# A change to a kernel

A Trainium2 kernel in raw Bass. Each change is traced through the code before it is run; then its result is given, and at the end why.

## The inputs

From the reference program:

~~~python
D_MODEL = 1024
BATCH = 1
SEQ = 512
DEPTH = 2
CHUNK = 64
Q_BLOCK = 128
HEAD_DIM = 64
A_HEADS = D_MODEL // HEAD_DIM
A_KV_HEADS = 4
IDX_HEADS = 8
IDX_DIM = 64
TOPK_MAX = 256
B_HEADS = D_MODEL // HEAD_DIM
D_FF = 4 * D_MODEL
ROPE_THETA = 10000.0
EPS = 1e-6
N_A = DEPTH // 2
N_B = DEPTH - N_A
A_Q = A_HEADS * HEAD_DIM
A_KV = A_KV_HEADS * HEAD_DIM
A_QI = IDX_HEADS * IDX_DIM
A_IN = A_Q + 2 * A_KV + A_QI + IDX_DIM + IDX_HEADS
A_SPLITS = [A_Q, A_Q + A_KV, A_Q + 2 * A_KV, A_Q + 2 * A_KV + A_QI, A_Q + 2 * A_KV + A_QI + IDX_DIM]
B_QK = B_HEADS * HEAD_DIM
B_KV_IN = 2 * B_QK + B_HEADS
N_MIXERS = 2
N_ATTN_LAYERS = (DEPTH + N_MIXERS - 1) // N_MIXERS
N_GMLP_LAYERS = DEPTH // N_MIXERS
N_HEADS = D_MODEL // HEAD_DIM
N_KV_HEADS = N_HEADS // 4
KV_GROUP = N_HEADS // N_KV_HEADS
Q_WIDTH = N_HEADS * HEAD_DIM
KV_WIDTH = N_KV_HEADS * HEAD_DIM
QKV_WIDTH = Q_WIDTH + 2 * KV_WIDTH
ROPE_PAIRS_AXIS = HEAD_DIM // 4
GRID_W = 64
GMLP_FFN = 6 * D_MODEL
N_MOD = 6
def setup_inputs(seed=0):
    out = dict(first_inputs(seed))
    for name, value in second_inputs(seed + 1).items():
        if name != "x":
            out[name + "_2"] = value
    return out
def setup_inputs(seed=0):
    import zlib
    import numpy as np
    out = dict(_drawn_inputs(seed))
    spreads = {}
    factors = {'g_attn_a': 3.299,
     'g_kv': 8.0,
     'g_attn_b': 8.0,
     'g_mlp': 4.682,
     'g_final': 5.289,
     'norm1_g_2': 2.997,
     'attn_q_norm_g_2': 8.0,
     'attn_k_norm_g_2': 8.0,
     'gmlp_b_in_2': 63.414,
     'gmlp_ln_g_2': 40.637,
     'gmlp_ln_b_2': 200.0,
     'gmlp_b_s_2': 43.427,
     'norm2_g_2': 8.0}
    for name, (base, spread) in spreads.items():
        noise = np.random.default_rng([zlib.crc32(name.encode()), seed]).standard_normal(out[name].shape)
        drawn = base * np.exp(spread * noise) if base else spread * noise
        out[name] = __import__('jax').numpy.asarray(drawn.astype(out[name].dtype))
    for name, factor in factors.items():
        out[name] = (out[name] * factor).astype(out[name].dtype)
    return out
~~~

## The kernel

This version passes the check below. Parts that the changes do not touch are left out, as marked.

~~~python
from contextlib import ExitStack
import numpy as np
import concourse.bass as bass
from concourse import mybir
ALU = mybir.AluOpType
ACT_F = mybir.ActivationFunctionType
F32 = mybir.dt.float32
F32R = mybir.dt.float32r
P = 128
S = 512
D = 1024
NT = S // P
KC = D // P
UC = 256
# ... lines 15 to 19 left out
MLP_ORDER = (("u", 0), ("u", 1), ("d", 0), ("u", 2), ("d", 1), ("u", 3), ("d", 2), ("d", 3))
class Gemm:
    def __init__(self, unit, tile, widths, by_token):
        self.unit, self.tile, self.widths, self.by_token = unit, tile, widths, by_token
# ... lines 24 to 28 left out
        self.end = tile + self.tiles
def gemm_table():
# ... lines 31 to 38 left out
    table, unit, tile, ends = {}, 0, 2 * NT, []
    for name, cols, by_token in order:
        g = table[name] = Gemm(unit, tile, [min(UC, cols - c) for c in range(0, cols, UC)], by_token)
# ... lines 42 to 44 left out
        unit += len(g.widths)
    return table, ends
GEMM, UNIT_END = gemm_table()
LAST_TILE = GEMM["m3d3"].end
# ... lines 49 to 54 stand in the diff
    shared = sum(x in SHARED for x in before)
    return KC * len(before), KC * len(before) - 3 * shared, 3 * shared
def low_parts(f, c):
    _, dve, pool = fill_base(f)
    if f not in SHARED:
        return dve + c + 1, pool
    return dve + c + 1 - (c + 2) // 3, pool + (c + 2) // 3
def square_base(e):
    n = EVENTS.index(e)
    extra = int(n > EVENTS.index("m1"))
# ... lines 65 to 71 left out
    def wait_ge(self, sem, value):
        if self.met.get(sem.name, 0) < value:
            self.met[sem.name] = value
            self.engine.wait_ge(sem, value)
# ... lines 76 to 78 left out
def body(nc, ctx, t, consts, out):
    def sem(name):
        return ctx.enter_context(nc.semaphore(name))
    def sb(name, shape, dt=F32, stack=ctx):
        return stack.enter_context(nc.sbuf_tensor(name, shape, dt))
    bank = [ctx.enter_context(nc.psum_tensor(f"bank{i}", [P, 512], F32)) for i in range(8)]
    def fill_up():
        at = -(-nc.sbuf_base // 32) * 32
# ... lines 87 to 91 left out
    HT = sb("HT", [P, KC, S])
    Xhi, Xlo = sb("Xhi", [P, KC, S], F32R), sb("Xlo", [P, KC, S], F32R)
    raw = [sb(f"raw{i}", [P, KC, UC]) for i in range(2)]
    whi = [sb(f"whi{i}", [P, KC, UC], F32R) for i in range(2)]
    wlo = [sb(f"wlo{i}", [P, KC, UC], F32R) for i in range(2)]
    tmp = [sb(f"tmp{i}", [P, S]) for i in range(4)]
    held = [sb(f"held{i}", [P, S]) for i in range(3)]
    rstd = sb("rstd", [P, S])
# ... lines 100 to 112 left out
    VEC, row, vec_rows = {}, 0, []
    for names, src in (
        (("g_attn_a",), t["g_attn_a"][0]), (("g_kv",), t["g_kv"]), (("g_attn_b",), t["g_attn_b"][0]),
        (("g_mlp0", "g_mlp1"), t["g_mlp"]), (("g_final",), t["g_final"]), (("n1_0", "n1_1"), t["norm1_g_2"]),
        (("n2_0", "n2_1"), t["norm2_g_2"]), (("c",), t["c_2"][0]), (("b_in",), t["gmlp_b_in_2"][0, 0:3072]),
    ):
# ... lines 119 to 124 left out
    for name, src in (("qg", t["attn_q_norm_g_2"]), ("kg", t["attn_k_norm_g_2"])):
        for half in range(2):
            vec_rows.append((R1[row:row + 1, 64 * half:64 * half + 64], src))
        VEC[name] = V1[:, row:row + 1]
# ... lines 129 to 148 left out
    Hhi, Hlo, ada, gained = [], [], [], None
    with ExitStack() as region:
        Hhi = [sb(f"Hhi{i}", [P, KC, S], F32R, region) for i in range(2)]
        Hlo = [sb(f"Hlo{i}", [P, KC, S], F32R, region) for i in range(2)]
        ada = [sb(f"ada{i}", [P, KC, UC], F32, region) for i in range(2)]
        gained = sb("gained", [P, S], F32, region)
    with ExitStack() as region:
        QB, KB, VB = sb("QB", [P, KC, S], F32, region), sb("KB", [P, KC, S], F32, region), sb("VB", [P, NT, D], F32, region)
# ... lines 157 to 180 left out
    ident_in, gain_in, vec_in, const_in, rope_in = (sem(n) for n in ("ident_in", "gain_in", "vec_in", "const_in", "rope_in"))
    x_in = [sem(f"x_in{i}") for i in range(NT)]
    raw_in = [sem(f"raw_in{i}") for i in range(2)]
    ada_in = [sem(f"ada_in{i}") for i in range(2)]
    tsum_in, rowa_in, bs_in, ln_in = (sem(n) for n in ("tsum_in", "rowa_in", "bs_in", "ln_in"))
    ws_in = [sem(f"ws_in{i}") for i in range(2)]
    out_done = sem("out_done")
    hi_done, lo_done, ada_step, ada_sum, mod_set, gain_set = (
        sem(n) for n in ("hi_done", "lo_done", "ada_step", "ada_sum", "mod_set", "gain_set"))
    tile_done, copied, h_set = sem("tile_done"), sem("copied"), sem("h_set")
    half_done = sem("half_done")
# ... lines 192 to 197 stand in the diff
    held_in, rot_full, rot_sin, rot_cos, rot_sum, rot_sump, key_copy, wi_full, wi_set = (
        sem(n) for n in ("held_in", "rot_full", "rot_sin", "rot_cos", "rot_sum", "rot_sump", "key_copy", "wi_full", "wi_set"))
    idx_full, idx_relu, idx_acc, idx_wt, idx_add, sel_step = (sem(n) for n in ("idx_full", "idx_relu", "idx_acc", "idx_wt", "idx_add", "sel_step"))
    sc_full, sc_out, ex_done, rc_done, pn_dve, pn_pool, tr_full, tr_act, tr_dve, pv_done = (
        sem(n) for n in ("sc_full", "sc_out", "ex_done", "rc_done", "pn_dve", "pn_pool", "tr_full", "tr_act", "tr_dve", "pv_done"))
    c_set, f_full, f_in, lf_act, lf_dve, cs_full, cq_set, ck_set, mh_set = (
        sem(n) for n in ("c_set", "f_full", "f_in", "lf_act", "lf_dve", "cs_full", "cq_set", "ck_set", "mh_set"))
    up_q, h_hi, up_r, h_lo = (sem(n) for n in ("up_q", "h_hi", "up_r", "h_lo"))
    hn_full, hn_root, hn_rec, hn_out, qn_sum, qn_root, qn_set = (
        sem(n) for n in ("hn_full", "hn_root", "hn_rec", "hn_out", "qn_sum", "qn_root", "qn_set"))
    z_root, z_recip, z_rows = (sem(n) for n in ("z_root", "z_recip", "z_rows"))
    gv_add, gv_act, gv_stat, gv_root, vn_act, vn_dve, ws_full, ws_set, ln_full, sum_full, side_set = (
        sem(n) for n in ("gv_add", "gv_act", "gv_stat", "gv_root", "vn_act", "vn_dve", "ws_full", "ws_set", "ln_full", "sum_full", "side_set"))
    gu_in, mix_full, mix_r, mix_q, y_hi, y_lo, o_act, o_dve, o_full = (
        sem(n) for n in ("gu_in", "mix_full", "mix_r", "mix_q", "y_hi", "y_lo", "o_act", "o_dve", "o_full"))
    ada_after = {GEMM[f"m{m}u0"].unit + 2 + i: 24 * m + i for m in range(2) for i in range(24)}
    def unit_source(u):
        name = max((g for g in GEMM if GEMM[g].unit <= u), key=lambda g: GEMM[g].unit)
        i = u - GEMM[name].unit
        k, at, r0 = GEMM[name].widths[i], UC * i, 0
        if name[0] == "m":
            m, g = int(name[1]), int(name[3])
            up, down = (t["w_up"], t["w_down"]) if m < 2 else (t["mlp_w_in_2"], t["mlp_w_out_2"])
            w = (up if name[2] == "u" else down)[m % 2]
            at, r0 = (at + g * D, 0) if name[2] == "u" else (at, g * D)
        elif name[:2] == "gu":
            w, at = t["gmlp_w_in_2"][0], at + int(name[2]) * D
# ... lines 225 to 234 left out
        if GEMM[name].by_token == 2:
            at, r0 = at - UC * (i % 2), r0 + D // 2 * (i % 2)
            return w[r0:r0 + D // 2, at:at + 2 * UC].rearrange("(c p) n -> p c n", p=P), k
        return w[r0:r0 + D, at:at + k].rearrange("(c p) n -> p c n", p=P), k
    def freed_table():
        table, n = [], {"copied": 4, "h_set": 4, "held_in": 0, "up_q": 0, "gv_add": 0, "gu_in": 0}
        sems = {"copied": copied, "h_set": h_set, "held_in": held_in, "up_q": up_q, "gv_add": gv_add, "gu_in": gu_in}
        table += [(h_set if c % 2 else copied, c // 2 + 1) for c in range(KC)]
        for name, gm in GEMM.items():
# ... lines 244 to 248 left out
            if name[0] == "g":
                by = "gv_add" if name == "gv" else "gu_in" if name[1] == "u" else "h_set"
            if name == "oc":
                n["h_set"] += KC
# ... lines 253 to 256 left out
    HALVES = [g.unit + i for g in GEMM.values() if g.by_token == 2 for i in range(0, len(g.widths), 2)]
    def by_rows(x):
        return x[:].rearrange("p (c h) n -> p c (h n)", h=2)
# ... lines 260 to 265 stand in the diff
        return S if a == "c" else (i + 1) * P
    def turned_by(a, r):
        return 48 * ATT[a] + r - r // 4, 16 * ATT[a] + r // 4 + 1
    def mix_parts(j):
        first, last = (P * j) // 192, (P * j + P - 1) // 192
        return [(0, P, first)] if first == last else [(0, 64, first), (64, 64, last)]
# ... lines 272 to 278 left out
    ROT_C = {15 + n: what for n, what in enumerate((("q", 0), ("q", 1), ("k", 0), ("q", 2), ("k", 1), ("q", 3), ("q", 4), ("q", 5), ("q", 6), ("q", 7)))}
    ROT_C_AT = {what: r for r, what in ROT_C.items()}
    def rotated(r):
        if r < 15:
            return held[r % 3]
# ... lines 284 to 289 stand in the diff
    def tensor_program(pe):
        pe_until = Until(pe)
        def wait_unit_half(u, half):
            pe_until.wait_ge(lo_done, 2 * u + half + 1)
        def wait_chunk(f, c):
            dve, pool = low_parts(f, c)
            pe_until.wait_ge(x_lo, dve)
            if pool and f in SHARED:
                pe_until.wait_ge(x_lop, pool)
        def wait_high(f, c):
            pe_until.wait_ge(x_hi, fill_base(f)[0] + c + 1)
# ... lines 301 to 331 stand in the diff
                    rows = min(P, gm.widths[i] - j)
                    g = gm.tile + o
                    b = bank[g % 4]
                    wait_bank(g)
                    for c in range(KC):
                        if j == 0 and c % 4 == 0:
                            wait_unit_half(u, c // 4)
                        if o == 0:
                            chunk(c)
                        pe.matmul(b[0:rows, :], whi[s][:, c, j:j + rows], hi[:, c, :], start=(c == 0), stop=False)
                        pe.matmul(b[0:rows, :], whi[s][:, c, j:j + rows], lo[:, c, :], start=False, stop=False)
                        m = pe.matmul(b[0:rows, :], wlo[s][:, c, j:j + rows], hi[:, c, :], start=False, stop=(c == KC - 1))
                    m.then_inc(tile_done, 1)
                    if after:
                        after(o)
                    o += 1
        def tm(name, chunk, after=None):
# ... lines 349 to 368 left out
        def tm_wide(name, chunk, after=None, first=None):
            gm = GEMM[name]
            if first:
                s = gm.unit % 2
                hi, lo = by_rows(whi[s]), by_rows(wlo[s])
# ... lines 374 to 386 left out
            for i in range(int(first is not None), len(gm.widths)):
                u, half = gm.unit + i, i % 2
                s = u % 2
                hi, lo = by_rows(whi[s]), by_rows(wlo[s])
                for q in range(NT):
# ... lines 392 to 395 left out
                    for k in range(KC // 2):
# ... lines 397 to 403 left out
                        m = pe.matmul(b[:], Xlo[:, c, q * P:(q + 1) * P], hi[:, k, :], start=False, stop=(c == KC - 1))
                    if half:
                        m.then_inc(tile_done, 1)
                        if after:
                            after(o)
                if not half:
                    m.then_inc(half_done, 1)
        X = (Xhi, Xlo)
        def to_rows(b, col, done, blocks=range(NT)):
# ... lines 413 to 421 stand in the diff
                    pe.matmul(bank[6 + i // 2][:, 2 * k + i % 2:2 * k + i % 2 + 1], total[:, i * P:(i + 1) * P], mean[:],
                              start=(k == 0 and i % 2 == 0), stop=False, skip_group_check=True)
            for h in range(2):
                if h:
                    pe_until.wait_ge(sq_done, done + KC * both)
                else:
                    pe_until.wait_ge(sq_half, half_base(e) + both)
                for k in range(both):
                    last = held[(both * (KC - 2) + k) % 3]
                    for i in (2 * h, 2 * h + 1):
# ... lines 432 to 439 stand in the diff
                pe_until.wait_ge(held_in, r + 1)
# ... lines 441 to 563 left out
        for i in range(4):
            wait_bank(GEMM["va"].end + i)
        attend("a",
               lambda h, i: QA[64 * (h % 2):64 * (h % 2) + 64, h // 2, i * P:(i + 1) * P],
# ... lines 568 to 574 stand in the diff
                if k:
                    pe_until.wait_ge(mod_set, k)
# ... lines 577 to 579 left out
            def after(stage, o):
                tile = 8 * stage + o
                if m < 2 and tile >= 4 and tile % 2 == 0 and tile // 2 - 2 < 24:
                    ada_sums(24 * m + tile // 2 - 2)
# ... lines 584 to 595 stand in the diff
                pe_until.wait_ge(*freed(GEMM["fb"].tile))
# ... lines 597 to 599 left out
            if o != 3:
# ... lines 601 to 607 stand in the diff
        tm_wide("vb", lambda c: wait_chunk("kv", c), after_vb)
        fm("qb", X, lambda c: wait_chunk("qb", c), first=lambda c: wait_high("qb", c))
        pe_until.wait_ge(cq_set, 2)
        pe_until.wait_ge(ck_set, 2)
        for i in range(4):
            wait_bank(GEMM["qb"].end + i)
        attend("b",
               lambda h, i: QB[64 * (h % 2):64 * (h % 2) + 64, h // 2, i * P:(i + 1) * P],
# ... lines 616 to 623 stand in the diff
            pe.matmul(bank[6 + n][:], head_mean[:], KS[n][:], start=True, stop=True).then_inc(hn_full, 1)
        def query_means(c):
# ... lines 626 to 628 left out
            for i in range(NT):
                m = pe.matmul(bank[6][:, 16 * i + 2 * c:16 * i + 2 * c + 2], tmp[c % 2][:, i * P:(i + 1) * P], head_mean[:, 0:P:64], start=True, stop=True)
# ... lines 631 to 645 left out
        fm("qc", X, lambda c: wait_chunk("c", c), after_qc)
# ... lines 647 to 653 left out
        for i in range(4):
            wait_bank(GEMM["vc"].end + i)
        attend("c",
               lambda h, i: QC[64 * (h % 2):64 * (h % 2) + 64, h // 2, i * P:(i + 1) * P],
# ... lines 658 to 665 stand in the diff
                k = (o - 5) // 4
# ... lines 667 to 669 left out
                for g in range(4):
                    m = pe.transpose(bank[4 + k % 2][:, g * P:(g + 1) * P], tmp[k % 2][:, g * P:(g + 1) * P], ident[:])
                m.then_inc(ws_full, 1)
            if o == 18:
                pe_until.wait_ge(ln_in, 32)
                pe_until.wait_ge(ws_set, 3)
                pe.transpose(bank[4][:, 0:48], tmp[2][0:48, 0:P], ident[0:48, 0:48]).then_inc(ln_full, 1)
# ... lines 677 to 693 left out
        for g in range(3):
# ... lines 695 to 697 left out
            def after_go(o, g=g):
                for j in MIX_AFTER[f"go{g}"].get(o, ()):
                    mix(j)
# ... lines 701 to 706 stand in the diff
            for half in range(2):
# ... lines 708 to 715 left out
                for c in range(4):
                    g = GEMM["m3d3"].tile + 4 * half + c
                    pe_until.wait_ge(*freed(g))
                    m = pe.transpose(b[:, c * P:(c + 1) * P], HT[:, 4 * half + c, i * P:(i + 1) * P], ident[:])
                m.then_inc(o_full, 1)
    def scalar_program(act):
        act_until = Until(act)
        def split(u):
            src, k = raw[u % 2], unit_width(u)
            for half in range(2):
                c0, c1 = 4 * half, 4 * half + 4
                if half == 0:
                    act_until.wait_ge(raw_in[u % 2], 16 * (u // 2 + 1))
                    if u - 2 in HALVES:
                        act_until.wait_ge(half_done, HALVES.index(u - 2) + 1)
                    elif u >= 2:
                        act_until.wait_ge(tile_done, UNIT_END[u - 2])
                act.activation(whi[u % 2][:, c0:c1, 0:k], src[:, c0:c1, 0:k], ACT_F.Copy).then_inc(hi_done, 1)
        def units(name, evacuate, ahead=0):
            gm, o = GEMM[name], 0
            for i, n in enumerate(gm.tiles_of):
                if ahead <= i < len(UNIT_END) - gm.unit - 1:
                    split(gm.unit + i + 1)
                for _ in range(n):
                    evacuate(o)
                    o += 1
        def wait_tile(g):
            act_until.wait_ge(tile_done, g + 1)
# ... lines 744 to 752 left out
        def square(e, g, c, gain=None):
            done, added = square_base(e)
            both = 1 if gain is None else 2
            if c == KC - 2:
                act.activation(warm[:], eps[:, 0:1], ACT_F.Sqrt)
            for h in range(1 + (c == KC - 1)):
                at = slice(256 * h, 256 * h + 256) if c == KC - 1 else slice(0, S)
                if c == KC - 1 and h == 0:
                    act_until.wait_ge(half_set, EVENTS.index(e) + 1)
                else:
                    act_until.wait_ge(*freed(g))
                for k, total in enumerate((rstd, gained)[:both]):
                    n = both * (c - 1) + k
                    q = total if c == 0 else held[n % 3]
                    if n >= 3:
                        act_until.wait_ge(sq_add, added + n - 2)
                    a = act.activation(q[:, at], HT[:, c, at], ACT_F.Square, scale=1.0 if k == 0 else gain[:, c:c + 1])
                    a.then_inc(sq_half if c == KC - 1 and h == 0 else sq_done, 1)
        def root(e, gain=False):
            n = EVENTS.index(e)
            for h in range(2):
                act_until.wait_ge(ms_full, 2 * n + h + 1)
# ... lines 775 to 780 stand in the diff
                wait_tile(g)
# ... lines 782 to 787 left out
                act.activation(held[r % 3][0:rows, :], bank[g % 4][0:rows, :], ACT_F.Copy).then_inc(held_in, 1)
# ... lines 789 to 793 left out
        def attend(a):
            base = 64 * ATT[a]
            for n in range(len(STEPS) + SUM + 1):
# ... lines 797 to 802 left out
                if TURN <= n < len(STEPS) + TURN:
                    w = width(a, STEPS[n - TURN][1])
                    for e in range(2):
                        r = 2 * (n - TURN) + e
                        if r % 4:
# ... lines 808 to 810 left out
                            act.activation(TURNED[a][r % 6][:, 0:w], bank[4 + e][:, 0:w], ACT_F.Copy).then_inc(tr_act, 1)
                if n > SUM and (n - SUM) % NT == 0:
                    c = (n - SUM) // NT - 1
                    act_until.wait_ge(pv_done, 32 * ATT[a] + n - SUM)
                    act.activation(Xhi[:, c, :], bank[6 + c % 2][:], ACT_F.Copy).then_inc(x_hi, 1)
        def mlp(m, last=None):
            for stage, (f, g) in enumerate(MLP_ORDER):
# ... lines 818 to 828 stand in the diff
                    act.activation(Hhi[g % 2][:, o, :], tmp[v % 2][:], ACT_F.Square).then_inc(h_hi, 1)
                def down(o, gm=gm, g=g):
                    if g == 3 and m < 3:
# ... lines 832 to 838 stand in the diff
                act_until.wait_ge(xsq_done, i)
# ... lines 840 to 842 left out
        act.activation(rcol[:, 0:NT], rcol[:, 0:NT], ACT_F.Sqrt, bias=eps[:, 0:1], scale=1.0 / D).then_inc(ms_root, 1)
        split(0)
        for c in range(0, KC, 2):
            wait_tile(c)
            act.activation(HT[:, c, :], bank[c % 4][:], ACT_F.Copy).then_inc(copied, 1)
# ... lines 848 to 880 left out
        def evac_va(o):
# ... lines 882 to 886 left out
            wait_tile(g)
# ... lines 888 to 908 stand in the diff
        units("fb", evac_fb)
        def evac_vb(o):
            g = GEMM["vb"].tile + o
            if o == 1:
# ... lines 913 to 915 left out
                act.activation(LF[:, 3, :], LF[:, 2, :], ACT_F.Exp, scale=-1.0).then_inc(lf_act, 1)
# ... lines 917 to 919 left out
            if o == 4:
                act_until.wait_ge(cs_full, 1)
                act_until.wait_ge(c_set, 6)
                for r in (32, 96):
                    act.activation(CQ[r:r + 16, :], bank[6][0:16, :], ACT_F.Copy, scale=8.0).then_inc(cq_set, 1)
            wait_tile(g)
            act.activation(VB[:, o % 4, S * (o // 4):S * (o // 4) + S], bank[g % 4][:], ACT_F.Copy).then_inc(copied, 1)
        units("vb", evac_vb)
# ... lines 928 to 936 stand in the diff
        def evac_kc(n):
            g = GEMM["kc"].tile + n
            wait_tile(g)
            act.activation(KH[n][:], bank[g % 4][:], ACT_F.Copy)
# ... lines 941 to 967 left out
        units("oc", lambda o: square("oc", GEMM["oc"].tile + o, o))
# ... lines 969 to 973 left out
        def evac_gv(o):
            i, at = o % 4, S * (o // 4)
# ... lines 976 to 1001 left out
            units(f"go{g}", lambda o, g=g: square("go", GEMM["go2"].tile + o, o) if g == 2 else None)
# ... lines 1003 to 1008 left out
    def vector_program(dve):
        dve_until = Until(dve)
        h_at = [0] * KC
# ... lines 1012 to 1015 left out
        def wait_tile(g):
            dve_until.wait_ge(tile_done, g + 1)
        def fill(f, gain, shift, rows, from_start=False):
            _, lo0, _ = fill_base(f)
            q0 = KC * NORMED.index(f)
            def low(c):
                q, hi, lo = tmp[c % 4][:], Xhi[:, c, :].bitcast(F32), Xlo[:, c, :]
# ... lines 1023 to 1043 left out
        def add_to_h(g, o, gate=None, halves=False):
            wait_tile(g)
            dve_until.wait_ge(h_set, h_at[o])
            b = bank[g % 4]
            for h in range(1 + halves):
                at = slice(256 * h, 256 * h + 256) if halves else slice(0, S)
                if gate is None:
                    d = dve.tensor_tensor(HT[:, o, at], b[:, at], HT[:, o, at], ALU.add)
                else:
# ... lines 1053 to 1058 stand in the diff
                for k, total in enumerate((rstd, gained)[:both]):
                    n = both * (c - 1) + k
                    dve_until.wait_ge(sq_done, done + both * c + k + 1)
                    if c > 1:
                        dve_until.wait_ge(sq_add, added + n + 1 - both)
                    dve.tensor_tensor(total[:], total[:], held[n % 3][:], ALU.add).then_inc(sq_add, 1)
        def recip(e):
            n = EVENTS.index(e)
            for h in range(2):
                dve_until.wait_ge(ms_root, 2 * n + h + 2)
                dve.reciprocal(rcol[:, NT + 2 * h:NT + 2 * h + 2], rcol[:, 2 * h:2 * h + 2]).then_inc(ms_recip, 1)
# ... lines 1070 to 1091 left out
        def attend(a, mask):
            base, hi0 = 64 * ATT[a], fill_base(a + "o")[0]
            for n in range(len(STEPS) + SUM + 1):
                if n < len(STEPS):
                    i = STEPS[n][1]
                    w = width(a, i)
                    for r in (2 * n, 2 * n + 1):
# ... lines 1099 to 1104 left out
                        if mk is None:
                            at = 16 * i + 2 * STEPS[n][0] + r % 2
# ... lines 1107 to 1129 left out
        def ada_block(k):
            src, a, cd = ada[k % 2], acc[k % 2], cond[:, 2, :]
# ... lines 1132 to 1144 left out
        def mod_gains():
# ... lines 1146 to 1151 left out
            dve.tensor_tensor(FG[:], GM[:, 0, :], VEC["g_final"], ALU.mult).then_inc(gain_set, 1)
        def mlp(m, gate=None):
            for stage, (f, g) in enumerate(MLP_ORDER):
                gm = GEMM[f"m{m}{f}{g}"]
                if m == 1 and stage == 7:
                    mod_gains()
                for o in range(KC):
                    tile = 8 * stage + o
                    if m < 2 and o % 2 == 0 and 2 <= tile < 50:
                        ada_block(24 * m + tile // 2 - 1)
                    if m < 2 and o % 2 == 0 and 4 <= tile < 52:
# ... lines 1163 to 1168 stand in the diff
                            dve_until.wait_ge(h_lo, v - 1)
                        dve.tensor_tensor(r[:], tmp[v % 2][:], tmp[v % 2][:], ALU.mult).then_inc(up_r, 1)
                        dve_until.wait_ge(h_hi, v + 1)
                        dve_until.wait_ge(up_r, v + 1)
                        dve.tensor_tensor(Hlo[g % 2][:, o, :], r[:], Hhi[g % 2][:, o, :].bitcast(F32), ALU.subtract).then_inc(h_lo, 1)
                    else:
# ... lines 1175 to 1180 stand in the diff
        dve.memset(ones[:], 1.0).then_inc(set_done, 1)
        dve_until.wait_ge(ms_root, 1)
        dve.reciprocal(rcol[:, NT:2 * NT], rcol[:, 0:NT]).then_inc(ms_recip, 1)
        for c in range(1, KC, 2):
            wait_tile(c)
            dve.tensor_copy(HT[:, c, :], bank[c % 4][:]).then_inc(h_set, 1)
            h_written(c)
        dve_until.wait_ge(vec_full, 1)
        dve.tensor_copy(V1[:, 0:KC], bank[4][:, 0:KC]).then_inc(vec_set, 1)
        dve_until.wait_ge(vec_set, 1)
        dve_until.wait_ge(rows_full, 1)
# ... lines 1192 to 1259 left out
        dve_until.wait_ge(vec_set, 2)
        dve.tensor_tensor(cond[:, 2, :], cond[:, 1, :], VEC["c"], ALU.mult).then_inc(silu_step, 1)
# ... lines 1262 to 1269 left out
        attend("a", mask_a)
# ... lines 1271 to 1284 stand in the diff
                          bf[:].unsqueeze(1).to_broadcast([P, NT, 16]), ALU.add).then_inc(f_in, 1)
        dve_until.wait_ge(f_in, 1)
# ... lines 1287 to 1291 left out
        dve.tensor_tensor(LF[:, 0, :], LF[:, 1, :], LF[:, 3, :], ALU.subtract).then_inc(lf_dve, 1)
        dve_until.wait_ge(cs_full, 1)
        dve_until.wait_ge(cq_set, 2)
# ... lines 1295 to 1308 stand in the diff
        recip("m1")
        dve_until.wait_ge(z_root, 2)
        dve.reciprocal(zcol[:, NT:2 * NT], zcol[:, 0:NT]).then_inc(z_recip, 1)
        wait_rows("m1")
        dve_until.wait_ge(gain_set, 5)
        fill("c", FG, mod(0, 0), bank[4])
        def key_norm(n):
# ... lines 1316 to 1318 left out
            dve.scalar_tensor_tensor(KH[n][:], KH[n][:], VEC["kg"], KS[n][:], ALU.mult, ALU.mult).then_inc(hn_out, 1)
# ... lines 1320 to 1346 left out
            add_to_h(GEMM["oc"].tile + o, o, mod(0, 2), halves=(o == KC - 1))
# ... lines 1348 to 1356 left out
        for o in range(GEMM["gv"].tiles):
            i, at, g = o % 4, S * (o // 4), GEMM["gv"].tile + o
# ... lines 1359 to 1422 left out
        wait_rows("go")
# ... lines 1424 to 1428 left out
    def gpsimd_program(pool):
        pool_until = Until(pool)
        def split(u):
            src, k = raw[u % 2], unit_width(u)
            for half in range(2):
# ... lines 1434 to 1443 stand in the diff
                        each(o)
                    o += 1
        def fill(f):
            hi0 = fill_base(f)[0]
            for c in (1, 4, 7):
                pool_until.wait_ge(x_hi, hi0 + c + 1)
                pool.tensor_tensor(Xlo[:, c, :], tmp[c % 4][:], Xhi[:, c, :].bitcast(F32), ALU.subtract).then_inc(x_lop, 1)
        def rotation(r, rope, rows=P):
            pool_until.wait_ge(rot_full, r + 1)
            pool_until.wait_ge(rope_in, 16 if r < 15 else 32)
            pool.tensor_tensor(rotated(r)[0:rows, :], rotated(r)[0:rows, :], rope[0:rows, 0, :], ALU.mult).then_inc(rot_cos, 1)
# ... lines 1455 to 1458 left out
        def attend(a, ahead=None):
# ... lines 1460 to 1484 left out
        units("ka", lambda o: rotation(12 + o, rope_a))
# ... lines 1486 to 1496 stand in the diff
        pool_until.wait_ge(c_set, 1)
# ... lines 1498 to 1503 left out
        pool.memset(CQ[0:16, :], 1.0).then_inc(c_set, 1)
# ... lines 1505 to 1511 stand in the diff
        units("qb")
        pool_until.wait_ge(ck_set, 2)
        pool_until.wait_ge(const_in, 64)
        def head_rows(c):
            if c >= 2:
                pool_until.wait_ge(sc_full, 64 + 8 * (c - 1))
            pool.tensor_scalar(MH[c % 2][:], CK[:], one_hot[:, c:c + 1], None, ALU.mult).then_inc(mh_set, 1)
        head_rows(0)
# ... lines 1520 to 1525 stand in the diff
            if o in (3, 4):
# ... lines 1527 to 1533 left out
        units("oc")
# ... lines 1535 to 1540 left out
    def sync_program(sp):
        sp_until = Until(sp)
        def load(u):
            if u >= 2:
                sp_until.wait_ge(lo_done, 2 * u - 2)
            src, k = unit_source(u)
            g = max((g for g in GEMM.values() if g.unit <= u), key=lambda g: g.unit)
            dst = by_rows(raw[u % 2]) if g.by_token == 2 else raw[u % 2][:, :, 0:k]
# ... lines 1549 to 1552 left out
                sp_until.wait_ge(tile_done, GEMM["ob" if layer else "oa"].tile + 1)
# ... lines 1554 to 1562 left out
        for dst, src in vec_rows[1:]:
            sp.dma_start(dst, src).then_inc(vec_in, 16)
        for dst, name in ((head_mean, "head_mean"), (perm[0], "perm_half"), (perm[1], "perm_pair"), (one_hot, "one_hot")):
# ... lines 1566 to 1571 left out
                sp_until.wait_ge(tile_done, GEMM["oa"].tile + 1)
# ... lines 1573 to 1653 left out
~~~

## The check

Each version is built for the chip and then run in the instruction-level simulator with its race detector on. The run must end, and the outputs must be finite and agree with the reference within bounds. A version can fail by a data race, a semaphore race, a deadlock, NaN or inf, wrong values, a read of memory that it has not written, or a refusal by the build. The simulator fills memory that was never written with NaN and refuses most reads of bytes that still belong to an earlier tile.

## Change 1, to the kernel above

~~~diff
--- before.py
+++ after.py
@@ -49,6 +49,7 @@
 NORMED = ("a", "m0", "kv", "qb", "m1", "c", "m2", "g", "m3")
 FILLS = ("a", "ao", "m0", "kv", "qb", "bo", "m1", "c", "co", "m2", "g", "m3")
 SHARED = ("a", "m0", "kv", "qb", "m1")
+PLAIN = ("m0", "kv", "m1")
 EVENTS = ("oa", "m0", "ob", "m1", "oc", "m2", "go")
 def fill_base(f):
     before = FILLS[:FILLS.index(f)]
@@ -192,6 +193,7 @@
     xq_done, x_hi, x_lo, x_lop = (sem(n) for n in ("xq_done", "x_hi", "x_lo", "x_lop"))
     half_set, sq_half, sq_done, sq_add, ms_full, ms_root, ms_recip, rows_full, rows_kept = (
         sem(n) for n in ("half_set", "sq_half", "sq_done", "sq_add", "ms_full", "ms_root", "ms_recip", "rows_full", "rows_kept"))
+    plain_hi, plain_lo, scaled = (sem(n) for n in ("plain_hi", "plain_lo", "scaled"))
     gs_dve, gs_act = (sem(n) for n in ("gs_dve", "gs_act"))
     set_done, xsq_done, vec_full, vec_set, silu_exp, silu_step = (
         sem(n) for n in ("set_done", "xsq_done", "vec_full", "vec_set", "silu_exp", "silu_step"))
@@ -260,6 +262,7 @@
     def unit_width(u):
         return next(g.widths[u - g.unit] for g in GEMM.values() if g.unit <= u < g.unit + len(g.widths))
     STEPS = [(c, i) for c in range(KC) for i in range(NT)]
+    PLAIN_AT = {"m0": (Hhi[1], Hlo[1]), "kv": (Hhi[0], Hlo[0]), "m1": (Hhi[1], Hlo[1])}
     ATT = {"a": 0, "b": 1, "c": 2}
     PROBS, TURNED = {"a": PA, "b": PBB, "c": PC}, {"a": TA, "b": TB, "c": TC}
     def width(a, i):
@@ -284,6 +287,7 @@
         kind, n = ROT_C[r]
         return KH[n] if kind == "k" else held[n % 3]
     FREED = freed_table()
+    EVENT_OF = {"m0": "oa", "kv": "m0", "m1": "ob"}
     VB_TURN = 0
     def freed(g):
         return FREED[g]
@@ -301,31 +305,40 @@
         def wait_bank(g):
             if g >= 4:
                 pe_until.wait_ge(*freed(g - 4))
-        def fm(name, source, chunk, after=None, first=None):
-            hi, lo = source
+        def fm(name, source, chunk, after=None, first=None, plain=None):
             gm, o = GEMM[name], 0
-            if first:
-                s = gm.unit % 2
+            leads = [(source, first, chunk)] if first else []
+            if plain:
+                at = KC * PLAIN.index(plain)
+                leads.insert(0, (PLAIN_AT[plain], lambda c: pe_until.wait_ge(plain_hi, at + c + 1), lambda c: pe_until.wait_ge(plain_lo, at + c + 1)))
+            for i, ((hi, lo), high, whole) in enumerate(leads):
+                u, g = gm.unit + i, gm.tile + o
+                s = u % 2
                 for j in range(2):
-                    wait_bank(gm.tile + j)
+                    wait_bank(g + j)
                 for c in range(KC):
                     if c % 4 == 0:
-                        wait_unit_half(gm.unit, c // 4)
-                    first(c)
+                        wait_unit_half(u, c // 4)
+                    if plain and i == 0 and c == 2:
+                        mean_squares(EVENT_OF[plain])
+                    if plain and i == 0 and c == 4:
+                        norm_rows(EVENT_OF[plain])
+                    high(c)
                     for j in range(2):
-                        b = bank[(gm.tile + j) % 4]
+                        b = bank[(g + j) % 4]
                         pe.matmul(b[:], whi[s][:, c, j * P:(j + 1) * P], hi[:, c, :], start=(c == 0), stop=False)
                         pe.matmul(b[:], wlo[s][:, c, j * P:(j + 1) * P], hi[:, c, :], start=False, stop=False)
-                    chunk(c)
+                    whole(c)
                     for j in range(2):
-                        m = pe.matmul(bank[(gm.tile + j) % 4][:], whi[s][:, c, j * P:(j + 1) * P], lo[:, c, :], start=False, stop=(c == KC - 1))
+                        m = pe.matmul(bank[(g + j) % 4][:], whi[s][:, c, j * P:(j + 1) * P], lo[:, c, :], start=False, stop=(c == KC - 1))
                         if c == KC - 1:
                             m.then_inc(tile_done, 1)
-                o = 2
+                o += 2
                 if after:
-                    after(0)
-                    after(1)
-            for i in range(int(first is not None), len(gm.widths)):
+                    after(o - 2)
+                    after(o - 1)
+            hi, lo = source
+            for i in range(len(leads), len(gm.widths)):
                 u = gm.unit + i
                 s = u % 2
                 for j in range(0, gm.widths[i], P):
@@ -413,9 +426,9 @@
             for i in blocks:
                 m = pe.matmul(b[:, i * P:(i + 1) * P], col[:, i:i + 1].to_broadcast([P, P]), ident[:], start=True, stop=True)
             m.then_inc(done, 1)
-        def norm_rows(e, gain=False):
+        def mean_squares(e, gain=False):
             done, added = square_base(e)
-            n, both = EVENTS.index(e), 1 + gain
+            both = 1 + gain
             pe_until.wait_ge(sq_add, added + (KC - 2) * both)
             for k, total in enumerate((rstd, gained)[:both]):
                 for i in range(NT):
@@ -432,8 +445,9 @@
                         m = pe.matmul(bank[6 + h][:, 2 * k + i % 2:2 * k + i % 2 + 1], last[:, i * P:(i + 1) * P], mean[:],
                                       start=False, stop=(k == both - 1 and i % 2 == 1), skip_group_check=True)
                 m.then_inc(ms_full, 1)
+        def norm_rows(e, gain=False):
             for h in range(2):
-                pe_until.wait_ge(ms_recip, 2 * n + h + 2)
+                pe_until.wait_ge(ms_recip, 2 * EVENTS.index(e) + h + 2)
                 to_rows(bank[4 if gain else 6], rcol[:, NT:2 * NT], rows_full, (2 * h, 2 * h + 1))
         def rotation(r, p, rows=P):
             if r < 15:
@@ -568,7 +582,6 @@
                lambda h, w: KA[h // 4][64 * (h % 2):64 * (h % 2) + 64, 0:w],
                lambda h, j: VA[:, j, 64 * (h // 4):64 * (h // 4) + 64])
         fm("oa", X, lambda c: wait_chunk("ao", c))
-        norm_rows("oa")
         def mlp(m):
             def ada_sums(k):
                 pe_until.wait_ge(ada_step, 8 * (k + 1))
@@ -584,12 +597,12 @@
             for stage, (f, g) in enumerate(MLP_ORDER):
                 name, done = f"m{m}{f}{g}", lambda o, stage=stage: after(stage, o)
                 if f == "u":
-                    fm(name, X, lambda c: wait_chunk(f"m{m}", c), done, first=(lambda c: wait_high(f"m{m}", c)) if g == 0 else None)
+                    fm(name, X, lambda c: wait_chunk(f"m{m}", c), done, first=(lambda c: wait_high(f"m{m}", c)) if g == 0 else None,
+                       plain=f"m{m}" if g == 0 and m < 2 else None)
                 else:
                     fm(name, (Hhi[g % 2], Hlo[g % 2]), lambda c, g=g: pe_until.wait_ge(h_lo, 32 * m + 8 * g + c + 1), done)
         mlp(0)
-        norm_rows("m0")
-        fm("kb", X, lambda c: wait_chunk("kv", c), first=lambda c: wait_high("kv", c))
+        fm("kb", X, lambda c: wait_chunk("kv", c), first=lambda c: wait_high("kv", c), plain="kv")
         fm("fb", X, lambda c: wait_chunk("kv", c))
         def after_vb(o):
             if o == VB_TURN:
@@ -601,7 +614,7 @@
                 return
             pe_until.wait_ge(lf_dve, 3)
             pe_until.wait_ge(tsum_in, 32)
-            pe_until.wait_ge(rows_kept, 1)
+            pe_until.wait_ge(rows_kept, PLAIN.index("kv") + 1)
             for i in range(NT):
                 m = pe.matmul(bank[6][0:16, P * i:S], LF[:, 0, 16 * i:16 * i + 16], tsum[:, 0:S - P * i], start=(i == 0), stop=(i == NT - 1))
             m.then_inc(cs_full, 1)
@@ -616,8 +629,8 @@
                lambda h, w: KB[64 * (h % 2):64 * (h % 2) + 64, h // 2, 0:w],
                lambda h, j: VB[:, j, 64 * h:64 * h + 64])
         fm("ob", X, lambda c: wait_chunk("bo", c))
-        norm_rows("ob")
         mlp(1)
+        mean_squares("m1", True)
         norm_rows("m1", True)
         def key_means(n):
             pe_until.wait_ge(held_in, 16 + n)
@@ -658,8 +671,10 @@
                lambda h, w: KCC[h // 4][64 * (h % 2):64 * (h % 2) + 64, 0:w],
                lambda h, j: VC[:, j, 64 * (h // 4):64 * (h // 4) + 64])
         fm("oc", X, lambda c: wait_chunk("co", c))
+        mean_squares("oc")
         norm_rows("oc")
         mlp(2)
+        mean_squares("m2")
         norm_rows("m2")
         def after_gv(o):
             if o in (5, 9, 13, 17):
@@ -701,6 +716,7 @@
             fm(f"gu{g}", X, lambda c: wait_chunk("g", c), after_gu)
             fm(f"go{g}", (Yhi, Ylo), lambda c, g=g: pe_until.wait_ge(y_lo, 8 * g + c + 1), after_go,
                first=lambda c, g=g: pe_until.wait_ge(y_hi, 8 * g + c + 1))
+        mean_squares("go")
         norm_rows("go")
         mlp(3)
         for i in range(NT):
@@ -775,6 +791,20 @@
                 act.activation(rcol[:, 2 * h:2 * h + 2], bank[6 + h][:, 2 * gain:2 * gain + 2], ACT_F.Sqrt, bias=eps[:, gain:gain + 1]).then_inc(ms_root, 1)
             for h in range(2 * gain):
                 act.activation(zcol[:, 2 * h:2 * h + 2], bank[6 + h][:, 0:2], ACT_F.Sqrt, bias=eps[:, 0:1]).then_inc(z_root, 1)
+        def plain(f, gain, g, c):
+            act_until.wait_ge(*freed(g))
+            if f == "kv" and c == 0:
+                act_until.wait_ge(tile_done, GEMM["m0d2"].end)
+            act.activation(PLAIN_AT[f][0][:, c, :], HT[:, c, :], ACT_F.Copy, scale=gain[:, c:c + 1]).then_inc(plain_hi, 1)
+        def keep_rows(f):
+            act_until.wait_ge(rows_full, 2 * EVENTS.index(EVENT_OF[f]) + 3)
+            act.activation(rstd[:], bank[6][:], ACT_F.Copy).then_inc(rows_kept, 1)
+        def unscaled(f, g, o):
+            if f in PLAIN and o < 2:
+                act_until.wait_ge(scaled, 2 * PLAIN.index(f) + o + 1)
+                return held[o]
+            wait_tile(g)
+            return bank[g % 4]
         def hold(name, r0, rows=P):
             def evacuate(o):
                 g, r = GEMM[name].tile + o, r0 + o
@@ -818,11 +848,11 @@
                 gm = GEMM[f"m{m}{f}{g}"]
                 def up(o, gm=gm, g=g):
                     v = 32 * m + 8 * g + o
-                    wait_tile(gm.tile + o)
+                    src = unscaled(f"m{m}" if g == 0 else None, gm.tile + o, o)
                     if v >= 2:
                         act_until.wait_ge(up_r, v - 1)
                         act_until.wait_ge(h_hi, v - 1)
-                    act.activation(tmp[v % 2][:], bank[(gm.tile + o) % 4][:], ACT_F.Relu).then_inc(up_q, 1)
+                    act.activation(tmp[v % 2][:], src[:], ACT_F.Relu).then_inc(up_q, 1)
                     act_until.wait_ge(up_q, v + 1)
                     if g >= 2 and o == 0:
                         act_until.wait_ge(tile_done, GEMM[f"m{m}d{g - 2}"].end)
@@ -832,7 +862,9 @@
                         if m == 1 and o == 0:
                             act_until.wait_ge(gs_act, 1)
                         square(f"m{m}", gm.tile + o, o, GS if m == 1 else None)
-                units(f"m{m}{f}{g}", up if f == "u" else down)
+                        if m == 0:
+                            plain("kv", VEC["g_kv"], gm.tile + o, o)
+                units(f"m{m}{f}{g}", up if f == "u" else down, ahead=int(m < 2 and stage == 0))
         for i in range(NT):
             act_until.wait_ge(x_in[i], 16)
             if i:
@@ -888,21 +920,26 @@
             act.activation(VA[:, o, :], bank[g % 4][:, 0:256], ACT_F.Copy).then_inc(copied, 1)
         units("va", evac_va)
         attend("a")
-        units("oa", lambda o: square("oa", GEMM["oa"].tile + o, o))
+        def evac_oa(o):
+            square("oa", GEMM["oa"].tile + o, o)
+            plain("m0", VEC["g_mlp0"], GEMM["oa"].tile + o, o)
+        act_until.wait_ge(vec_set, 3)
+        units("oa", evac_oa)
         root("oa")
+        split(GEMM["m0u0"].unit + 1)
         fill("m0", None, GEMM["oa"].end)
+        keep_rows("m0")
         mlp(0)
         root("m0")
+        split(GEMM["kb"].unit + 1)
         fill("kv", None, GEMM["m0u3"].end)
-        act_until.wait_ge(rows_full, 2 * EVENTS.index("m0") + 3)
-        act.activation(rstd[:], bank[6][:], ACT_F.Copy).then_inc(rows_kept, 1)
+        keep_rows("kv")
         def keep_heads(name, dst):
             def evacuate(o):
-                g = GEMM[name].tile + o
-                wait_tile(g)
-                act.activation(dst[:, o, :], bank[g % 4][:], ACT_F.Copy).then_inc(copied, 1)
+                src = unscaled("kv" if name == "kb" else None, GEMM[name].tile + o, o)
+                act.activation(dst[:, o, :], src[:], ACT_F.Copy).then_inc(copied, 1)
             return evacuate
-        units("kb", keep_heads("kb", KB))
+        units("kb", keep_heads("kb", KB), ahead=1)
         def evac_fb(o):
             wait_tile(GEMM["fb"].tile)
             act.activation(FT[:], bank[GEMM["fb"].tile % 4][0:16, :], ACT_F.Copy).then_inc(copied, 1)
@@ -928,9 +965,14 @@
         fill("qb", None, GEMM["vb"].end)
         units("qb", keep_heads("qb", QB))
         attend("b")
-        units("ob", lambda o: square("ob", GEMM["ob"].tile + o, o))
+        def evac_ob(o):
+            square("ob", GEMM["ob"].tile + o, o)
+            plain("m1", VEC["g_mlp1"], GEMM["ob"].tile + o, o)
+        units("ob", evac_ob)
         root("ob")
+        split(GEMM["m1u0"].unit + 1)
         fill("m1", None, GEMM["ob"].end)
+        keep_rows("m1")
         mlp(1)
         root("m1", True)
         fill("c", mod(0, 0), GEMM["m1u3"].end)
@@ -1053,6 +1095,15 @@
                     d = dve.scalar_tensor_tensor(HT[:, o, at], b[:, at], gate[:, o:o + 1], HT[:, o, at], ALU.mult, ALU.add)
                 d.then_inc(half_set if halves and h == 0 else h_set, 1)
             h_written(o)
+        def plain(f, gain, c):
+            hi, lo = PLAIN_AT[f]
+            dve_until.wait_ge(plain_hi, KC * PLAIN.index(f) + c + 1)
+            dve_until.wait_ge(h_set, h_at[c])
+            dve.scalar_tensor_tensor(lo[:, c, :], HT[:, c, :], gain[:, c:c + 1], hi[:, c, :].bitcast(F32), ALU.mult, ALU.subtract).then_inc(plain_lo, 1)
+        def scale_tile(f, g, o):
+            dve_until.wait_ge(rows_kept, PLAIN.index(f) + 1)
+            wait_tile(g)
+            dve.tensor_tensor(held[o][:], bank[g % 4][:], rstd[:], ALU.mult).then_inc(scaled, 1)
         def add_square(e, c, both=1):
             done, added = square_base(e)
             if 0 < c < KC - 1:
@@ -1163,6 +1214,8 @@
                         ada_out(24 * m + tile // 2 - 2)
                     if f == "u":
                         v = 32 * m + 8 * g + o
+                        if m < 2 and g == 0 and o < 2:
+                            scale_tile(f"m{m}", gm.tile + o, o)
                         r = tmp[2 + v % 2]
                         dve_until.wait_ge(up_q, v + 1)
                         if v >= 2:
@@ -1175,6 +1228,8 @@
                         add_to_h(gm.tile + o, o, gate, halves=(m < 3 and g == 3 and o == KC - 1))
                         if g == 3 and m < 3:
                             add_square(f"m{m}", o, 2 if m == 1 else 1)
+                            if m == 0 and o < KC - 1:
+                                plain("kv", VEC["g_kv"], o)
         dve.memset(eps[:, 0:1], EPS).then_inc(set_done, 1)
         dve.memset(eps[:, 1:2], EPS * EPS).then_inc(set_done, 1)
         dve.memset(mean[:], 1.0 / D).then_inc(set_done, 1)
@@ -1271,14 +1326,21 @@
         for o in range(KC):
             add_to_h(GEMM["oa"].tile + o, o, halves=(o == KC - 1))
             add_square("oa", o)
+            if o == 0:
+                dve_until.wait_ge(vec_set, 3)
+            if o < KC - 1:
+                plain("m0", VEC["g_mlp0"], o)
         recip("oa")
+        plain("m0", VEC["g_mlp0"], KC - 1)
         wait_rows("oa")
-        dve_until.wait_ge(vec_set, 3)
         fill("m0", VEC["g_mlp0"], None, bank[6])
         mlp(0)
         recip("m0")
+        plain("kv", VEC["g_kv"], KC - 1)
         wait_rows("m0")
         fill("kv", VEC["g_kv"], None, bank[6])
+        for o in range(2):
+            scale_tile("kv", GEMM["kb"].tile + o, o)
         dve_until.wait_ge(f_full, 1)
         dve_until.wait_ge(vec_in, 16 * (len(vec_rows) - 1))
         dve.tensor_tensor(LF[:, 0, :].rearrange("p (i h) -> p i h", h=16), bank[5][:, 0:NT * 16].rearrange("p (i h) -> p i h", h=16),
@@ -1295,14 +1357,17 @@
         dve_until.wait_ge(c_set, 6)
         for o in (0, 64):
             dve.tensor_scalar(CK[o:o + 16, :], bank[6][0:16, :], -8.0, None, ALU.mult).then_inc(ck_set, 1)
-        dve_until.wait_ge(rows_kept, 1)
+        dve_until.wait_ge(rows_kept, PLAIN.index("kv") + 1)
         fill("qb", VEC["g_attn_b"], None, rstd)
         dve_until.wait_ge(tsum_in, 32)
         attend("b", lambda i, w: tri[:, 384 - i * P:384 - i * P + w])
         for o in range(KC):
             add_to_h(GEMM["ob"].tile + o, o, halves=(o == KC - 1))
             add_square("ob", o)
+            if o < KC - 1:
+                plain("m1", VEC["g_mlp1"], o)
         recip("ob")
+        plain("m1", VEC["g_mlp1"], KC - 1)
         wait_rows("ob")
         fill("m1", VEC["g_mlp1"], None, bank[6])
         mlp(1)
@@ -1434,10 +1499,10 @@
                 c0, c1 = 4 * half, 4 * half + 4
                 pool_until.wait_ge(hi_done, 2 * u + half + 1)
                 pool.tensor_tensor(wlo[u % 2][:, c0:c1, 0:k], src[:, c0:c1, 0:k], whi[u % 2][:, c0:c1, 0:k].bitcast(F32), ALU.subtract).then_inc(lo_done, 1)
-        def units(name, each=None):
+        def units(name, each=None, ahead=0):
             gm, o = GEMM[name], 0
             for i, n in enumerate(gm.tiles_of):
-                if gm.unit + i + 1 < len(UNIT_END):
+                if ahead <= i < len(UNIT_END) - gm.unit - 1:
                     split(gm.unit + i + 1)
                 for _ in range(n):
                     if each:
@@ -1486,11 +1551,13 @@
         units("va", lambda o: rotation(14, rope_a) if o == 0 else None)
         attend("a")
         units("oa")
+        split(GEMM["m0u0"].unit + 1)
         fill("m0")
         def mlp(m):
-            for f, g in MLP_ORDER:
-                units(f"m{m}{f}{g}")
+            for stage, (f, g) in enumerate(MLP_ORDER):
+                units(f"m{m}{f}{g}", ahead=int(m < 2 and stage == 0))
         mlp(0)
+        split(GEMM["kb"].unit + 1)
         fill("kv")
         pool_until.wait_ge(tile_done, GEMM["m0d3"].end)
         pool.memset(CK[:], 0.0).then_inc(c_set, 1)
@@ -1505,7 +1572,7 @@
         pool_until.wait_ge(c_set, 5)
         pool.memset(CQ[64:80, :], 1.0).then_inc(c_set, 1)
         pool_until.wait_ge(c_set, 6)
-        units("kb")
+        units("kb", ahead=1)
         units("fb")
         units("vb")
         fill("qb")
@@ -1520,6 +1587,7 @@
         head_rows(1)
         attend("b", head_rows)
         units("ob")
+        split(GEMM["m1u0"].unit + 1)
         fill("m1")
         mlp(1)
         def rotations_c(o):
~~~

### Trace

1. Hunks in order:
- Constants: `PLAIN`, `PLAIN_AT`, `EVENT_OF`; semaphores `plain_hi`, `plain_lo`, `scaled`.
- `fm`: a list of lead units. The plain lead reads `Hhi`/`Hlo` and calls `mean_squares` at c == 2 and `norm_rows` at c == 4.
- `norm_rows` is split in two; the PE calls and the `rows_kept` wait follow.
- ACT: new `plain`, `keep_rows`, `unscaled`; `up`, `down`, `keep_heads`, `evac_oa`, `evac_ob`; early `split(unit+1)`; `units(..., ahead)`.
- DVE: `plain` writes `Hlo`, and `scale_tile` writes `held[0]`/`held[1]` from the bank and `rstd`. Calls surround recip and fill.
- Pool: early `split`, `ahead` in `units`.

2. Is the storage of `PLAIN_AT` free? `Hhi[0]`, `Hhi[1]`, `Hlo[0]`, `Hlo[1]` take 16 KiB per partition each, in that order; `QB`, `KB`, `VB` lie over the first three. For "kv" the pair is `Hhi[0]`/`Hlo[0]`, last read by m0d2. ACT waits `tile_done, GEMM["m0d2"].end` at c == 0, and DVE follows through `plain_hi`. `KB` lies on `Hhi[1]`, which m0d3 has finished reading when a kb tile is done. For "m0" and "m1" the `h_set` of an oa or ob tile follows PE work issued after the attention. These places close.

3. Does the plain lead deadlock for m0? PE at c = 0, 1 needs `plain_hi` 1, 2 and `plain_lo` 1, 2. DVE supplies low parts 0 to 6 inside its oa loop, before `recip("oa")`. At c == 2 PE does `mean_squares`, which needs the squares of all oa chunks; ACT's `square(7)` and `plain(7)` need only `half_set` and `h_set`. ACT `root` follows, then DVE `recip` raises `ms_recip` to 2 and 3 (n = 0), which `norm_rows` awaits at c == 4. DVE `plain(7)` comes after recip and feeds c = 7. No cycle.

4. Unit order: ACT and Pool both split `m0u0.unit + 1` before their fills, and `ahead=1` skips it at i = 0. `split(unit+2)` occurs after tiles 0 and 1 and waits for the first lead unit's end. No unit is split twice or missed. `copied` and `up_q` keep one increment per tile, so `FREED` still counts correctly.

5. Rows: `rows_full` targets are 3, 5, 7 for oa, m0, ob; `rows_kept` is 1, 2, 3, matching `PLAIN.index`+1. Does ACT's read of bank 6 collide with the DVE fill? `keep_rows` follows ACT's fill, whose high parts await the DVE products. The PE write in `ada_sums` goes to bank 7, and it comes at tile 4 or later, after `wait_bank` has seen tile 0's `up_q`, which is behind `keep_rows`. `rstd` is next rewritten by ACT after it has awaited `scaled` 2.

6. `held[0]` and `held[1]`: the last square readers on PE are ahead of `rows_full`, and DVE waits `rows_kept`. ACT reads after `scaled`. Closed.

7. The waits that `up` gives up. Previously `wait_tile(gm.tile + o)` for o = 0 meant that the PE had consumed every X chunk. That unit called `chunk(c)`, so `wait_chunk` awaited `x_lo` and, for a SHARED fill, `x_lop`. Thus all Pool low parts were finished before `act.activation(tmp[v % 2][:], ...)` overwrote `tmp`. Now tiles 0 and 1 come from the plain lead, whose waits are `plain_hi` and `plain_lo` only. `wait_chunk("m0", c)` first occurs in the second lead, for tiles 2 and 3.

8. Who reads `tmp` last in fill m0? Pool's fill runs c = 1, 4, 7: `tensor_tensor(Xlo[:, c, :], tmp[c % 4][:], Xhi...)`, thus `tmp[1]`, `tmp[0]`, `tmp[3]`. DVE handles the others. With eight chunks and four buffers, reusing `tmp[1]` at c = 5 requires Pool part c = 1, but no chunk 8 or 11 exists to demand parts 4 and 7.

9. Is Pool's read of `tmp[0]` at c = 4 ordered before ACT's Relu at v = 0? The chain into ACT is: DVE products, ACT high parts, `rows_full`, `rows_kept` 1, then DVE `scale_tile`, which waits `rows_kept` and the lead's tile 0, then `scaled` 1. `if v >= 2` skips the other waits. None of these contains `x_lop`. Pool's earlier `lo_done` increments precede its fill, so they do not cover it either.

10. Is the same true of `tmp[3]`? At v = 1 DVE sets `r = tmp[2 + v % 2]`, which is `tmp[3]`, and writes the square after `up_q` 2. That needs `scaled` 2 and plain tile 1, again without `x_lop`. Pool's read at c = 7 starts after the last `x_hi`, its final instruction of the fill, so nothing orders it against this write. The ada blocks start at tile 2, hence add no wait at tiles 0 and 1. The DVE fill body (lines 1023 to 1043) is left out; its printed purpose needs no closing wait on Pool, and the diff adds none. The m1 case repeats it: v = 32 writes `tmp[0]`, v = 33 writes `tmp[3]`.

11. For "kv", `keep_heads` writes `KB` only; later use of `tmp` by fill qb follows `f_full`, whose fb matmuls waited for all chunks. No fault there.

12. Weighing: numbering, deadlock and storage close. The remaining fault is the write-after-read on `tmp[0]` and `tmp[3]` against Pool's low parts, previously ordered through PE's `x_lop` wait. Pool often finishes in time, so values might be right, but a race detector should report the pair. The reservation is an unseen wait in the fill body. Forecast: data race first, in the first two tiles of m0u0.

Verdict before the run: it fails with a data race (chance of passing: 24 in 100).

### Result

The version failed with a data race.

~~~text
RaceCondition: Single-core race (core 0)
WRITE(tmp0) without proper synchronization with prior op READ(tmp0) which is Pool instruction #109, but this WRITE is only synchronized with Pool instructions through #108.
Prior Instruction I-21906 :  PL TensorTensor wait:S[x_hi]>=21 out=[dt.float32r@Xlo_set+2048:[[4096, 128], [1, 512]]] in=[dt.float32@tmp0_set:[[512, 128], [1, 512]], dt.float32@Xhi_set+2048:[[4096, 128], [1, 512]]] op=AluOpType.subtract  update:S[x_lop]++1
Current Instruction I-14398 : ACT Activation wait:S[scaled]>=1 out=[dt.float32@tmp0_set:[[512, 128], [1, 512]]] in=[dt.float32@held0_set:[[512, 128], [1, 512]], 0, 1, 0] func=ActivationFunctionType.Relu  update:S[up_q]++1
~~~

## Trying a fix

Steps 7 to 10 already found this fault. The refused WRITE(tmp0) is ACT's Relu behind `scaled` 1, and Pool #109 is the c = 4 part behind `x_hi` 21. `unscaled` must await all three `x_lop` parts, covering `tmp[3]` through `up_q` and also m1.

~~~diff
--- before.py
+++ after.py
@@ -802,4 +802,5 @@
         def unscaled(f, g, o):
             if f in PLAIN and o < 2:
+                act_until.wait_ge(x_lop, low_parts(f, KC - 1)[1])
                 act_until.wait_ge(scaled, 2 * PLAIN.index(f) + o + 1)
                 return held[o]
~~~

The new wait asks for 6, 9 and 15 in m0, kv and m1, which covers Pool's parts 1, 4 and 7. ACT then writes `tmp[0]` after them, and DVE writes `tmp[3]` after `up_q`. Pool's fill needs only `hi_done` and `x_hi`, both raised by ACT earlier, so no cycle arises. Later increments follow the counted ones on Pool. The remaining risk is a second fault in the kv or m1 lead, hidden by this early stop. Chance of passing: 80 in 100.

The patched version passed the check.

The run confirms the added order: the check ends without the race; the patched version was not run on a chip. It cures the fault at its source. ACT's first write in m0 and m1 gives up its overlap with Pool's last low parts, and in kv the wait is surplus, since `keep_heads` writes only `KB`. "`unscaled` must await" is false: a wait in `scale_tile` before `scaled` orders both writes too. No run tested the m1 or `tmp[3]` order alone.

## Why change 1 failed

The deciding rule is in the Trainium skill's architecture overview: engines run independently, and unsynchronised access to the same memory is a real hazard. In the passing kernel `wait_tile` protected the write, since tile 0 needed `wait_chunk` for every chunk, and so Pool's three low parts. A chip could compute `Xlo` chunk 4 from overwritten data; not run.

The trace in hindsight. The trace's forecast was right. Steps 7 and 9 decided it: the lost `x_lop` wait, and the read at c = 4 against the Relu at v = 0.

Step 3 is false where it says that `square(7)` and `plain(7)` "need only `half_set` and `h_set`". `square` also waits for `sq_add`: with n = 6 the value is `added` + 4. DVE's `add_square` supplies it, so there is still no cycle. Step 7 is false where it says that the plain lead's waits are `plain_hi` and `plain_lo` "only". The lead also waits for its banks, for `lo_done`, and in `mean_squares` and `norm_rows` for `sq_add`, `sq_half`, `sq_done` and `ms_recip`. None of these is a wait for `x_lop`, so the step's conclusion stands.

Steps 5, 8 and 10 rested partly on left-out lines: the bank written by `ada_sums` and the waits in DVE's fill. The message settles that the fill brings ACT no order past #108. Step 9 is too broad where it says that none of the chain contains `x_lop`: #108 is by the printed Pool code the chunk 1 part, which increments only `x_lop`. The order up to it fits step 8's reuse of `tmp[1]` at c = 5, in the left-out fill. What the chain lacks is `x_lop` for chunks 4 and 7. The message does not name the `tmp[3]` pair of step 10; the patched version orders that one too, through `up_q`.

To carry over. When a consumer's first tiles move to a path with fewer input waits, list what the old tile wait implied for scratch buffers too. Check each later writer of that scratch against the last reads on every engine.
